# A change to a kernel

A Trainium2 kernel in raw Bass. Each change is traced through the code before it is run; then its result is given, and at the end why.

## The inputs

From the reference program:

~~~python
D_MODEL = 1024
BATCH = 1
SEQ = 256
DEPTH = 2
DEC_BATCH = 1
DEC_SEQ = 64
PAST_LEN = 512
CHUNK = 64
Q_BLOCK = 128
N_MIXERS = 2
N_DIFF_LAYERS = (DEPTH + 1) // 2
N_FOX_LAYERS = DEPTH // 2
DIFF_HEADS = 8
DIFF_HD = D_MODEL // (2 * DIFF_HEADS)
FOX_HEADS = 16
FOX_HD = D_MODEL // FOX_HEADS
N_GROUPS = 4
EXPERTS_PER_GROUP = 4
N_EXPERTS = N_GROUPS * EXPERTS_PER_GROUP
TOP_K_IN_GROUP = 2
D_EXPERT = 512
EPS = 1e-6
NEG_INF = -1e30
kernel_name = 'hybrid_diff_fox_hmoe_stream_step'
~~~

The reference program's inputs, by name, type and shape:

~~~text
x_prompt: float32 [1, 256, 1024]
x_sample: float32 [1, 64, 1024]
cache_diff_k: float32 [1, 1, 512, 8, 128]
cache_diff_v: float32 [1, 1, 512, 8, 128]
cache_fox_k: float32 [1, 1, 512, 16, 64]
cache_fox_v: float32 [1, 1, 512, 16, 64]
cache_fox_logf: float32 [1, 1, 512, 16]
norm_mix: float32 [2, 1024]
norm_ffn: float32 [2, 1024]
diff_w_in: float32 [1, 1024, 3072]
diff_w_out: float32 [1, 1024, 1024]
diff_q_norm: float32 [1, 64]
diff_k_norm: float32 [1, 64]
diff_lambda_q1: float32 [1, 64]
diff_lambda_k1: float32 [1, 64]
diff_lambda_q2: float32 [1, 64]
diff_lambda_k2: float32 [1, 64]
diff_subln: float32 [1, 128]
fox_w_in: float32 [1, 1024, 4112]
fox_b_f: float32 [1, 16]
fox_w_out: float32 [1, 1024, 1024]
fox_q_norm: float32 [1, 64]
fox_k_norm: float32 [1, 64]
moe_w_group: float32 [2, 1024, 4]
moe_b_group: float32 [2, 4]
moe_w_expert: float32 [2, 1024, 16]
moe_b_expert: float32 [2, 16]
moe_w_gate: float32 [2, 16, 1024, 512]
moe_w_up: float32 [2, 16, 1024, 512]
moe_w_down: float32 [2, 16, 512, 1024]
~~~

## The kernel

This version passes the check below. Parts that the changes do not touch are left out, as marked.

~~~python
from contextlib import ExitStack
import math
import numpy as np
import concourse.bass as bass
from concourse import mybir
F32 = mybir.dt.float32
F32R = mybir.dt.float32r
I32 = mybir.dt.int32
ALU = mybir.AluOpType
ACT = mybir.ActivationFunctionType
AX = mybir.AxisListType.X
P = 128
D = 1024
SEQ, DEC, PAST = 256, 64, 512
TILES = 3
TOK = TILES * P
KB = D // P
HD = 64
PAIRS = D // P
FOX_HEADS = 16
GROUPS, PER_GROUP, EXPERTS = 4, 4, 16
F = 512
EPS = 1e-6
SCALE = HD ** -0.5
CHUNK = 64
CAP = 64
LAMBDA_INIT = 0.8 - 0.6 * math.exp(0.0)
ROWS = [128, 128, 64]
PTILES = PAST // P
SMALL = 9
RAW, HI, EXTRA = 6, 4, 5
SLOTS = RAW + HI + EXTRA
UNIT = 2048
IN_BLOCKS = [6, 8]
OUT_BLOCKS = D // F
MPAIRS = EXPERTS // 2
GSLOTS = PER_GROUP * CAP
DT_BANK = [4, 7]
BACK = [5, 3, 0]
C_ID, C_IOTA, C_TRI, C_BEFORE, C_AFTER, C_ONE = (i * P for i in range(6))
C_VALID = 6 * P
C_PRIO = C_VALID + TILES
C_WIDTH = C_PRIO + EXPERTS + 1
KEYS = [128, 256, 576]
BCOL = [0, 128, 384]
BIAS = 960
# ... lines 47 to 68 left out
def plan():
    tenant, uses = [0] * SLOTS, [0] * SLOTS
    count = [0, 0]
    ins, outs, moe = [], [], []
    def place(slot, end):
        U = Unit()
        U.n, U.slot, U.end = count[0], slot, end
        U.free = tenant[slot]
        uses[slot] += 1
        U.arrivals = 16 * uses[slot]
        tenant[slot] = end
        count[0] += 1
        return U
    for l in range(2):
        units = []
        for q in range(2 * IN_BLOCKS[l] + 2 * OUT_BLOCKS):
            U = place(q % RAW, count[0] + 1)
# ... lines 86 to 107 left out
IN, OUT, MOE = plan()
def build(nc, A):
    with ExitStack() as ctx:
        S = lambda name: ctx.enter_context(nc.semaphore(name))
        start = (nc.sbuf_base + 63) // 32 * 32
        at = [start]
        def sb(name, shape, dt=F32, offset=None):
            size = (int(np.prod(shape[1:])) * 4 + 31) // 32 * 32
            if offset is None:
                offset = at[0]
                at[0] += size
            return nc.alloc_sbuf_tensor_at(name, shape, dt, offset=offset)
# ... lines 120 to 127 left out
        ident = cst[:, C_ID:C_ID + P]
        iota = cst[:, C_IOTA:C_IOTA + P]
        tri = cst[:, C_TRI:C_TRI + P]
        before = cst[:, C_BEFORE:C_BEFORE + P]
        after = cst[:, C_AFTER:C_AFTER + P]
# ... lines 133 to 136 left out
        gain_at = at[0]
# ... lines 138 to 167 left out
        region = at[0]
# ... lines 169 to 202 left out
        top = at[0]
        at[0] = region
        h2T = sb("h2T", [P, KB, TOK])
        xT = sb("xT", [P, KB, GSLOTS], offset=region)
        y_hi = sb("y_hi", [P, D], F32R, offset=region + 8 * D)
        pick = sb("pick", [P, TILES, GSLOTS], F32R)
        pickT = sb("pickT", [P, 2, TILES, P], F32R)
        hidT = sb("hidT", [P, 4, P])
        r_ = sb("router", [P, 800])
# ... lines 212 to 217 left out
        h2_lo = sb("h2_lo", [P, TILES, D], F32R, offset=h_at)
        h2_hi = sb("h2_hi", [P, TILES, D], F32R, offset=qk_at)
# ... lines 220 to 223 left out
        def rt(*shape):
            n = int(np.prod(shape))
            ap = r_[:, rcol[0]:rcol[0] + n]
            rcol[0] += n
            if len(shape) == 2:
                ap = ap.rearrange("p (a b) -> p a b", a=shape[0])
            return ap
# ... lines 231 to 235 left out
        ps = ctx.enter_context(nc.psum_tensor("ps", [P, 8, 512], F32))
# ... lines 237 to 246 left out
        def link(eng, which, ins):
            chain[which] += 1
            s = dve_chain if which == "dve" else pool_chain
            ins.then_inc(s, 1)
            eng.wait_ge(s, chain[which])
        per_layer = dict(
# ... lines 253 to 256 left out
            mixed=24, dT_done=24, dT_copied=24, pv_done=24, o_done=24, o_zeroed=1, o_sqd=24, o_r=24, o_normed=24, o_tr=6,
            o_hi=6, o_lo=6, out_done=4, low_out_moved=2, x_mid=6,
            sq1=3, rstd1=3, h_ready1=3, tr1=6, ev1=6, h2hi=3, h2lo=3, logits=1, logit_sb=2, gexp=2, selected=1, ranks=2,
            routed=1, pick_ready=4, gathered=16, x_act=8, x_dve=8, pT_done=8, pickT_ready=8, slot_gated=8, silu_done=8,
            hid_done=8, hT_done=8, hT_copied=8, y0_done=16, y_hi=16, y_lo=16, back_done=24, x_added=24)
        L = {name: S(name) for name in per_layer}
        BEFORE = [{name: l * n for name, n in per_layer.items()} for l in range(2)]
        OV = [{name: S(f"{name}{l}") for name in ("flag_ready", "over_load", "over_used", "over_act", "over_hid", "over_tr",
# ... lines 265 to 268 left out
        W_IN = [A["diff_w_in"][0], A["fox_w_in"][0]]
        W_OUT = [A["diff_w_out"][0], A["fox_w_out"][0]]
        K_CACHE = [A["cache_diff_k"].rearrange("a b s h d -> (a b s) (h d)"), A["cache_fox_k"].rearrange("a b s h d -> (a b s) (h d)")]
        V_CACHE = [A["cache_diff_v"].rearrange("a b s h d -> (a b s) (h d)"), A["cache_fox_v"].rearrange("a b s h d -> (a b s) (h d)")]
        K_OUT = [[A[n].rearrange("a b s h d -> (a b s) (h d)") for n in ("new_diff_k_prompt", "new_diff_k_sample")],
                 [A[n].rearrange("a b s h d -> (a b s) (h d)") for n in ("new_fox_k_prompt", "new_fox_k_sample")]]
        V_OUT = [[A[n].rearrange("a b s h d -> (a b s) (h d)") for n in ("new_diff_v_prompt", "new_diff_v_sample")],
# ... lines 276 to 278 left out
        def token_rows(prompt, sample, t):
            return prompt[t * P:(t + 1) * P, :] if t < 2 else sample[0:DEC, :]
        def items():
            for j in range(3 * PAIRS):
                yield j, j // 3, j % 3
        def new_keys_T(j, l):
            if l == 0:
                return ps[0:DEC, DT_BANK[j % 2], 4 * DEC:5 * DEC]
            return ps[0:DEC, 5, 0:P]
        def hi_part(dst, i):
            t, half = divmod(i, 2)
            n, ks = ROWS[t], slice(4 * half, 4 * half + 4)
            return dst[:, ks, t * P:t * P + n], ps[:, i, :].rearrange("p (k n) -> p k n", k=4)[:, :, 0:n]
        def lo_part(dst_hi, dst_lo, i):
            t, half = divmod(i, 2)
            ks = slice(4 * half, 4 * half + 4)
            if t < 2:
                return dst_lo[:, ks, t * P:(t + 1) * P]
            return dst_hi[:, ks, 2 * P + DEC:3 * P]
        def in_kind(b):
            return "qqkkvvgg"[b]
        def acc(b, t):
            return ps[:, 3 * (b % 2) + t, :]
        def src_proj(w, b, half):
            return w[half * 512:(half + 1) * 512, b * F:(b + 1) * F].rearrange("(k p) n -> p k n", p=P)
        def src_moe(l, e, kind, half):
            name = {"g": "moe_w_gate", "u": "moe_w_up", "d": "moe_w_down"}[kind]
            w = A[name][l]
            w = w[bass.ds(e, 1), :, :]
            return w.rearrange("e (p h k) n -> p (e h) (k n)", p=P, h=2)[:, half, :]
        def wait_sum(eng, B, name, units, b, t):
            if t < TILES - 1:
                eng.wait_ge(L[name], B[name] + 2 * b + t + 1)
            else:
                eng.wait_ge(units_used, units[2 * b + 1].end)
        def buffer(slot):
            if slot < RAW:
                return w_raw[:, slot, :]
            return w_more[:, slot - RAW, :] if slot < RAW + HI else w_extra[slot - RAW - HI][:, :]
        def couple(l, i, kind, half):
            return MOE[l][6 * i + 2 * "gud".index(kind) + half]
        def matrix_end(l, i, kind):
            return couple(l, i, kind, 1)[1].end
        OVER_SLOTS = [RAW + HI + i for i in range(EXTRA)] + [4]
        block = ctx.enter_context(nc.Block())
        @block.sync
        def _(sp):
            for t in range(TILES):
                sp.dma_start(x[0:ROWS[t], t, :], token_rows(x_p, x_s, t)).then_inc(x_loaded[t], 16)
            sp.dma_start(gain[:, 0, :], A["norm_mix"][0, :].partition_broadcast(P)).then_inc(gain_loaded[0][0], 16)
            sp.dma_start(ident, A["c_consts"][:, C_ID:C_ID + P]).then_inc(ident_loaded, 16)
            def load_unit(U, src, shape=None):
                if U.free:
                    sp.wait_ge(units_used, U.free)
                dst = buffer(U.slot)
                sp.dma_start(dst if shape is None else dst.rearrange("p (k n) -> p k n", n=shape), src).then_inc(raw_ready[U.slot], 16)
            def load_in(l, blocks):
                for b in blocks:
                    if l == 0 and b == 1:
                        sp.dma_start(cst[:, C_ID + P:], A["c_consts"][:, C_ID + P:]).then_inc(const_loaded, 16)
                    for half in range(2):
                        load_unit(IN[l][2 * b + half], src_proj(W_IN[l], b, half), F)
            def load_experts(l):
                attention_over = False
                for i in range(MPAIRS):
                    for kind in "gud":
                        for half in range(2):
                            for j, U in enumerate(couple(l, i, kind, half)):
                                if U.slot >= RAW + HI and not attention_over:
                                    attention_over = True
                                    sp.wait_ge(L["pv_done"], BEFORE[l]["pv_done"] + 3 * PAIRS)
                                    sp.wait_ge(L["v_stored"], BEFORE[l]["v_stored"] + 16 * TILES)
                                load_unit(U, src_moe(l, 2 * i + j, kind, half))
# ... lines 352 to 373 left out
        def _(pool):
# ... lines 375 to 399 left out
            def rms(B, squares, done):
                for t in range(TILES):
                    ts = slice(t, t + 1)
                    pool.wait_ge(L[squares], B[squares] + t + 1)
                    link(pool, "pool", pool.tensor_scalar(mean[:, ts], ss[:, ts], 1.0 / D, EPS, ALU.mult, ALU.add))
                    pool.tensor_tensor(rstd[:, ts], mean[:, ts], neghalf[:, 0:1], ALU.pow).then_inc(L[done], 1)
            for l in range(2):
                B = BEFORE[l]
# ... lines 408 to 415 left out
                def load_keys(p):
                    cols = slice(p * P, (p + 1) * P)
                    if p >= 2:
                        pool.wait_ge(L["past_tr"], B["past_tr"] + p - 1)
                    pool.dma_start(k_past[:, p % 2, :, :], K_CACHE[l][:, cols].rearrange("(i p) n -> p i n", p=P)).then_inc(L[f"k_loaded{p % 2}"], 16)
                def load_values(p):
                    cols = slice(p * P, (p + 1) * P)
                    if p >= 2:
                        pool.wait_ge(L["pv_done"], B["pv_done"] + 3 * (p - 2) + 3)
                    pool.dma_start(v_past[:, p % 2, :, :], V_CACHE[l][:, cols].rearrange("(i p) n -> p i n", p=P)).then_inc(L[f"v_loaded{p % 2}"], 16)
# ... lines 426 to 462 left out
                def head_rms(c0, c1):
                    m, r = ms[0][:, c0:c1], rr[0][:, c0:c1]
                    k = (1.0 - LAMBDA_INIT) ** 2
                    pool.wait_ge(L["o_sqd"], B["o_sqd"] + c1)
                    link(pool, "pool", pool.tensor_scalar(m, m, 1.0 / (P * k), EPS / k, ALU.mult, ALU.add))
                    pool.tensor_tensor(r, m, neghalf[:, 0:c1 - c0], ALU.pow).then_inc(L["o_r"], c1 - c0)
# ... lines 469 to 493 left out
        def _(act):
            A_ = nc.scalar.activation
            def split_hi(U):
                act.wait_ge(raw_ready[U.slot], U.arrivals)
                if U.hfree:
                    act.wait_ge(units_used, U.hfree)
                A_(w_hi[:, U.hslot, :], w_raw[:, U.slot, :], ACT.Copy).then_inc(hi_ready, 1)
            for l in range(2):
                B = BEFORE[l]
# ... lines 503 to 539 left out
                def alibi(p):
                    if p >= 2:
                        act.wait_ge(L["max_done"], B["max_done"] + 3 * (p - 2) + 3)
                    A_(bias[:, p % 2, :], dist[:, :], ACT.Copy, scale=2.0 ** -(p + 1)).then_inc(L["bias_ready"], 1)
# ... lines 544 to 588 left out
                def square_head(j, p, t):
                    act.wait_ge(L["o_done"], B["o_done"] + j + 1)
                    if j >= 2:
                        act.wait_ge(L["o_sqd"], B["o_sqd"] + j - 1)
                    A_(o_sq[:, j % 2, :], o[:, t, p * P:(p + 1) * P], ACT.Square, accum_out=ms[0][:, j:j + 1]).then_inc(L["o_sqd"], 1)
                def past_keys(p):
                    act.wait_ge(L["past_tr"], B["past_tr"] + p + 1)
                    A_(kT_past[:, p % 2, :], ps[:, 5, :], ACT.Copy).then_inc(L["past_ev"], 1)
                def exps(j, t):
                    act.wait_ge(L["neg_done"], B["neg_done"] + j + 1)
                    n = KEYS[t]
                    for c in range(2 if t < 2 else 1):
                        s = probs[:, j % 3, c * n:(c + 1) * n]
                        ins = A_(s, s, ACT.Exp, bias=nmx[:, j % 3, c:c + 1], scale=SCALE, accum_out=sm[:, j % 3, c:c + 1])
                    ins.then_inc(L["exp_done"], 1)
                def copy_dT(j, p, t):
                    act.wait_ge(L["dT_done"], B["dT_done"] + j + 1)
                    if j >= 2:
                        act.wait_ge(L["pv_done"], B["pv_done"] + j - 1)
                    bank, q = ps[:, DT_BANK[j % 2], :], (DEC if l == 0 else P)
                    if t < 2:
                        n = KEYS[t] * (1 if l == 0 else 2)
                        A_(dT[:, j % 2, 0:n], bank[:, 0:n], ACT.Copy).then_inc(L["dT_copied"], 1)
                    else:
                        A_(dT[:, j % 2, 0:4 * q], bank[:, 0:4 * q], ACT.Copy)
                        A_(dT[0:DEC, j % 2, 4 * q:5 * q], new_keys_T(j, l), ACT.Copy).then_inc(L["dT_copied"], 1)
                its = list(items())
                past_keys(0)
# ... lines 617 to 635 left out
                for i in range(2 * TILES):
                    t, half = divmod(i, 2)
                    act.wait_ge(L["o_tr"], B["o_tr"] + i + 1)
                    dst, src = hi_part(oT_hi, i)
                    A_(dst, src, ACT.Copy).then_inc(L["o_hi"], 1)
                def move_out(b):
                    wait_sum(act, B, "out_done", OUT[l], b, 2)
                    if b == 0:
                        act.wait_ge(L["v_stored"], B["v_stored"] + 16 * TILES)
                    A_(low_out[:, b, :], acc(b, 2)[DEC:P, :], ACT.Copy).then_inc(L["low_out_moved"], 1)
                split_hi(OUT[l][3])
                move_out(0)
# ... lines 648 to 657 left out
                for t in range(TILES):
                    for half in range(2):
                        i = 2 * t + half
                        act.wait_ge(L["tr1"], B["tr1"] + i + 1)
                        A_(h2T[:, 4 * half:4 * half + 4, t * P:(t + 1) * P], ps[:, i, :].rearrange("p (k n) -> p k n", k=4), ACT.Copy).then_inc(L["ev1"], 1)
                for t in range(TILES):
                    A_(h2_hi[:, t, :], h2[:, t, :], ACT.Copy).then_inc(L["h2hi"], 1)
                act.wait_ge(L["logit_sb"], B["logit_sb"] + 1)
                A_(ge, gd, ACT.Exp).then_inc(L["gexp"], 1)
                act.wait_ge(L["logit_sb"], B["logit_sb"] + 2)
                A_(e2, dv, ACT.Exp).then_inc(L["gexp"], 1)
                def slots_T(g):
                    for q in (0, 2):
                        act.wait_ge(L["gathered"], B["gathered"] + 4 * g + q + 1)
                        A_(xT[:, 2 * q:2 * q + 2, :].rearrange("p k n -> p (k n)"), ps[:, 5, :], ACT.Copy).then_inc(L["x_act"], 1)
                def copy_pickT(i):
                    act.wait_ge(L["pT_done"], B["pT_done"] + i + 1)
                    A_(pickT[:, i % 2, :, :].rearrange("p t n -> p (t n)"), ps[:, 7, 64:448], ACT.Copy).then_inc(L["pickT_ready"], 1)
                def outputs_hi(i):
                    for c in range(2):
                        if c == 0:
                            act.wait_ge(L["y0_done"], B["y0_done"] + 2 * i + 2)
                        else:
                            act.wait_ge(units_used, matrix_end(l, i, "d"))
                        A_(y_hi[:, c * F:(c + 1) * F], ps[:, 3 + c, :], ACT.Copy).then_inc(L["y_hi"], 1)
                slots_T(0)
                copy_pickT(0)
                for i in range(MPAIRS):
                    if i >= 1:
                        outputs_hi(i - 1)
                        act.wait_ge(L["hT_done"], B["hT_done"] + i)
                    act.wait_ge(units_used, matrix_end(l, i, "g"))
                    A_(hid[:, :], ps[:, 0, :], ACT.Silu).then_inc(L["silu_done"], 1)
                    act.wait_ge(L["hT_done"], B["hT_done"] + i + 1)
                    A_(hidT[:, :, :].rearrange("p k n -> p (k n)"), ps[:, 2, :], ACT.Copy).then_inc(L["hT_copied"], 1)
                    if i + 1 < MPAIRS:
                        copy_pickT(i + 1)
                    if i % 2 == 1 and i + 1 < MPAIRS:
                        slots_T((i + 1) // 2)
                outputs_hi(MPAIRS - 1)
                act.wait_ge(OV[l]["flag_ready"], 1)
                flag_v = act.value_load(flag[0:1, 0:1])
                with act.If(flag_v > 0):
                    for i in range(2 * TILES):
                        t, half = divmod(i, 2)
                        act.wait_ge(OV[l]["over_h2tr"], i + 1)
                        A_(h2T[:, 4 * half:4 * half + 4, t * P:(t + 1) * P], ps[:, i, :].rearrange("p (k n) -> p k n", k=4), ACT.Copy).then_inc(OV[l]["over_h2T"], 1)
                    with act.Fori(0, EXPERTS) as e:
                        for t in range(TILES):
                            act.wait_ge(OV[l]["over_used"], e * 18 + 18 + 6 * t + 2)
                            A_(hid[:, :], ps[:, 0, :], ACT.Silu).then_inc(OV[l]["over_act"], 1)
                            act.wait_ge(OV[l]["over_tr"], e * TILES + t + 1)
                            A_(hidT[:, :, :].rearrange("p k n -> p (k n)"), ps[:, 2, :], ACT.Copy).then_inc(OV[l]["over_ht"], 1)
                            act.wait_ge(OV[l]["over_x"], e * TILES + t + 1)
        @block.tensor
        def _(pe):
            mm, tr = nc.tensor.matmul, nc.tensor.transpose
            def split_mm(out, a_hi, a_lo, b_hi, b_lo, start, stop):
                mm(out, a_hi, b_hi, start=start, stop=False)
                mm(out, a_hi, b_lo, start=False, stop=False)
                return mm(out, a_lo, b_hi, start=False, stop=stop)
            def stay_busy(bank, n):
                for _ in range(n):
                    mm(ps[:, bank, 0:256], ident, cst[:, 0:256], start=True, stop=True)
            def unit_parts(U, n):
                hi = w_hi[:, U.hslot, :].rearrange("p (k n) -> p k n", n=n)
                lo = w_lo[:, U.slot, :].rearrange("p (k n) -> p k n", n=n)
                return hi, lo
            def every(src, k, n):
                return src.rearrange("p (q k) -> p k q", k=n)[:, k, :]
            def transposes(B, src, ready, done, counts=(1, 2, 3), tiles=range(TILES), spread=False):
                for i in range(2 * tiles[0], 2 * tiles[-1] + 2):
                    t, half = divmod(i, 2)
                    pe.wait_ge(L[ready], B[ready] + counts[t])
                    for k in range(4):
                        c = (4 * half + k) * P
                        block = every(src[:, t, :], 4 * half + k, KB) if spread else src[:, t, c:c + P]
                        ins = tr(ps[:, i, k * P:(k + 1) * P], block, ident)
                    ins.then_inc(L[done], 1)
            def project(B, units, b, a_hi, a_lo, low, done, free, last_transposes):
                for half in range(2):
                    U = units[2 * b + half]
# ... lines 740 to 761 left out
            for l in range(2):
                B = BEFORE[l]
                transposes(B, h, "h_ready0", "tr0", tiles=(0, 1))
                def last_in():
                    transposes(B, h, "h_ready0", "tr0", tiles=(2,))
# ... lines 767 to 793 left out
                def free_in(b, t):
                    if b >= 2 and t == 2:
                        pe.wait_ge(L["low_added"], B["low_added"] + b - 1)
                    elif b >= 2:
                        if in_kind(b - 2) in "qk":
                            pe.wait_ge(L["qk_n1"], B["qk_n1"] + 3 * (b - 2) + t + 1)
                        else:
                            pe.wait_ge(L["v_copied"], B["v_copied"] + 3 * (b - 6) + t + 1)
                def transpose_qk(b):
                    for t in range(TILES):
                        i = 3 * b + t
                        pe.wait_ge(L["qk_normed"], B["qk_normed"] + i + 1)
                        if i >= 2:
                            pe.wait_ge(L["qk_evac"], B["qk_evac"] + i - 1)
                        elif l == 1:
                            pe.wait_ge(fox["off_lo"], 2)
                        n = ROWS[t]
                        for k in range(4):
                            ins = tr(ps[:, 6 + i % 2, k * P:k * P + n], qk[0:n, b % 2, t, k * P:(k + 1) * P], ident[0:n, 0:n])
                        ins.then_inc(L["qk_tr"], 1)
# ... lines 814 to 822 left out
                def past_keys(p):
                    pe.wait_ge(L[f"k_loaded{p % 2}"], B["k_loaded0"] + 16 * (p // 2 + 1))
                    if p == 0:
                        pe.wait_ge(L["low_added"], B["low_added"] + IN_BLOCKS[l])
                    else:
                        pe.wait_ge(L["past_ev"], B["past_ev"] + p)
                        if l == 1 and p >= 2:
                            pe.wait_ge(L["dT_copied"], B["dT_copied"] + 3 * (p - 2) + 3)
                    for i in range(PTILES):
                        ins = tr(ps[:, 5, i * P:(i + 1) * P], k_past[:, p % 2, i, :], ident)
                    ins.then_inc(L["past_tr"], 1)
                def offsets(out, head, n, width, a, stop=True):
                    if width == P:
                        sel = ident_r[0:FOX_HEADS, head:head + 1].to_broadcast([FOX_HEADS, P])
                    else:
                        sel = pick_heads[:, head // 2, :]
                    mm(out, sel, off_hi[:, a:a + n], start=False, stop=False)
                    return mm(out, sel, off_lo[:, a:a + n], start=False, stop=True)
# ... lines 841 to 934 left out
                def last_out():
                    transposes(B, o, o_ready, "o_tr", counts=last_items, tiles=(2,))
# ... lines 937 to 957 left out
                    ins = mm(ps[:, 2, 0:16], ones, sel[:, t, :], start=(t == 0), stop=(t == TILES - 1))
                ins.then_inc(L["ranks"], 1)
                pe.wait_ge(L["h2lo"], B["h2lo"] + TILES)
                def gather(g):
                    pe.wait_ge(L["pick_ready"], B["pick_ready"] + g + 1)
                    if g >= 1:
                        pe.wait_ge(L["x_added"], B["x_added"] + 3 * (2 * g - 2) + 1)
                    for q in range(4):
                        if q == 2:
                            pe.wait_ge(L["x_act"], B["x_act"] + 2 * g + 1)
                        if q == 3:
                            pe.wait_ge(L["x_dve"], B["x_dve"] + 2 * g + 1)
                        for k in range(2):
                            out = ps[:, 5 + q % 2, k * GSLOTS:(k + 1) * GSLOTS]
                            for t in range(TILES):
                                mm(out, every(h2_hi[:, t, :], 2 * q + k, KB), pick[:, t, :], start=(t == 0), stop=False)
                                ins = mm(out, every(h2_lo[:, t, :], 2 * q + k, KB), pick[:, t, :], start=False, stop=(t == TILES - 1))
                        ins.then_inc(L["gathered"], 1)
                def slots(i):
                    cols = slice(i % 2 * P, i % 2 * P + P)
                    if i == 0:
                        pe.wait_ge(L["routed"], B["routed"] + 1)
                    else:
                        pe.wait_ge(L["slot_gated"], B["slot_gated"] + i)
                    for t in range(TILES):
                        mm(ps[:, 7, 448:480], pick[:, t, cols], gates_hl[:, t, :], start=(t == 0), stop=(t == TILES - 1))
                    for t in range(TILES):
                        ins = tr(ps[:, 7, 64 + t * P:64 + (t + 1) * P], pick[:, t, cols].bitcast(F32), ident)
                    ins.then_inc(L["pT_done"], 1)
                def into(i, kind, bank):
                    for half in range(2):
                        pair = couple(l, i, kind, half)
                        for U in pair:
                            pe.wait_ge(raw_ready[U.slot], U.arrivals)
                        for k in range(4):
                            kb = 4 * half + k
                            for j, U in enumerate(pair):
                                c = i % 2 * P + j * CAP
                                ins = mm(ps[j * CAP:(j + 1) * CAP, bank, :], xT[:, kb, c:c + CAP], buffer(U.slot)[:, k * F:(k + 1) * F],
                                         start=(kb == 0), stop=(kb == KB - 1))
                                if k == 3:
                                    ins.then_inc(units_used, 1)
                def down(i):
                    pe.wait_ge(L["hT_copied"], B["hT_copied"] + i + 1)
                    for half in range(2):
                        pair = couple(l, i, "d", half)
                        for U in pair:
                            pe.wait_ge(raw_ready[U.slot], U.arrivals)
                        for n in range(4):
                            c, k = (n % 2, n // 2) if half == 0 else (n // 2, n % 2)
                            fb = 2 * half + k
                            for j, U in enumerate(pair):
                                ins = mm(ps[j * CAP:(j + 1) * CAP, 3 + c, :], hidT[:, fb, j * CAP:(j + 1) * CAP],
                                         buffer(U.slot)[:, k * D + c * F:k * D + (c + 1) * F], start=(fb == 0), stop=(fb == 3))
                                if n == 3:
                                    ins.then_inc(units_used, 1)
                                elif half == 1 and n == 1:
                                    ins.then_inc(L["y0_done"], 1)
                def back(i, tiles):
                    for t in tiles:
                        for c in range(2):
                            pe.wait_ge(L["y_lo"], B["y_lo"] + 2 * i + (c + 1 if t == 0 else 2))
                            cs = slice(c * F, (c + 1) * F)
                            out = ps[:, BACK[t] + c, :]
                            mm(out, pickT[:, i % 2, t, :], y_hi[:, cs], start=True, stop=False)
                            ins = mm(out, pickT[:, i % 2, t, :], y_lo[:, cs], start=False, stop=True)
                        ins.then_inc(L["back_done"], 1)
                gather(0)
                slots(0)
                for i in range(MPAIRS):
                    if i % 2 == 0:
                        pe.wait_ge(L["x_act"], B["x_act"] + i + 2)
                        pe.wait_ge(L["x_dve"], B["x_dve"] + i + 2)
                    if i >= 1:
                        pe.wait_ge(L["silu_done"], B["silu_done"] + i)
                    if i >= 2:
                        pe.wait_ge(L["x_added"], B["x_added"] + 3 * (i - 1))
                    into(i, "g", 0)
                    if i >= 1:
                        pe.wait_ge(L["hid_done"], B["hid_done"] + i)
                    into(i, "u", 1)
                    if i >= 1:
                        pe.wait_ge(L["pickT_ready"], B["pickT_ready"] + i)
                        back(i - 1, (0, 1))
                        pe.wait_ge(L["hT_copied"], B["hT_copied"] + i)
                    pe.wait_ge(L["hid_done"], B["hid_done"] + i + 1)
                    for k in range(4):
                        ins = tr(ps[:, 2, k * P:(k + 1) * P], every(hid[:, :], k, 4), ident)
                    ins.then_inc(L["hT_done"], 1)
                    if i >= 1:
                        back(i - 1, (2,))
                    if i + 1 < MPAIRS:
                        if i % 2 == 0:
                            slots(i + 1)
                        else:
                            pe.wait_ge(L["pick_ready"], B["pick_ready"] + (i + 1) // 2 + 1)
                            slots(i + 1)
                            gather((i + 1) // 2)
                    if i >= 1:
                        pe.wait_ge(L["x_added"], B["x_added"] + 3 * (i - 1) + 2)
                    down(i)
                pe.wait_ge(L["pickT_ready"], B["pickT_ready"] + MPAIRS)
                back(MPAIRS - 1, range(TILES))
                pe.wait_ge(OV[l]["flag_ready"], 1)
# ... lines 1062 to 1095 left out
        def _(dve):
            v = nc.vector
            def split_lo(U):
                dve.wait_ge(hi_ready, U.p + 1)
                v.tensor_tensor(w_lo[:, U.slot, :], w_raw[:, U.slot, :], w_hi[:, U.hslot, :].bitcast(F32), ALU.subtract).then_inc(lo_ready, 1)
            def norm(B, rstd_name, which, l, dst, done, tiles=range(TILES)):
                for t in tiles:
                    dve.wait_ge(L[rstd_name], B[rstd_name] + t + 1)
                    v.scalar_tensor_tensor(dst[:, t, :], x[:, t, :], rstd[:, t:t + 1], gain[:, which, :], ALU.mult, ALU.mult).then_inc(L[done], 1)
            v.memset(x[DEC:P, 2, :], 0.0).then_inc(x_padded, 1)
            for l in range(2):
                B = BEFORE[l]
# ... lines 1108 to 1121 left out
                if l == 1:
                    v.tensor_copy(pick_heads[:, :, :].rearrange("h p (c n) -> h (p c) n", c=2),
                                  ident[0:FOX_HEADS, 0:FOX_HEADS].unsqueeze(2).to_broadcast([FOX_HEADS, FOX_HEADS, DEC])).then_inc(fox["heads_ready"], 1)
                    dve.wait_ge(fox["wf_hi"], 1)
                    v.tensor_tensor(w_f_lo[:, :, :], w_f[:, :, :], w_f_hi[:, :, :].bitcast(F32), ALU.subtract).then_inc(fox["wf_lo"], 1)
# ... lines 1127 to 1146 left out
                def offsets_lo():
                    dve.wait_ge(fox["off_hi"], 1)
                    v.scalar_tensor_tensor(off_lo[:, 0:320], ps[0:FOX_HEADS, 7, 0:320], -1.0 / SCALE, off_hi[:, 0:320].bitcast(F32),
                                           ALU.mult, ALU.subtract).then_inc(fox["off_lo"], 1)
                    dve.wait_ge(fox["off_hi"], 2)
                    v.scalar_tensor_tensor(off_lo[:, 320:832], ps[0:FOX_HEADS, 6, 0:512], 1.0 / SCALE, off_hi[:, 320:832].bitcast(F32),
                                           ALU.mult, ALU.subtract).then_inc(fox["off_lo"], 1)
                def add_low(b):
                    dve.wait_ge(L["low_moved"], B["low_moved"] + b + 1)
                    low = low_rows[:, b % 2, :]
                    v.tensor_tensor(low, low, acc(b, 2)[0:DEC, :], ALU.add).then_inc(L["low_added"], 1)
# ... lines 1158 to 1262 left out
                def norm_head(j, p, t):
                    dve.wait_ge(L["o_r"], B["o_r"] + j + 1)
                    vw = o[:, t, p * P:(p + 1) * P]
                    v.scalar_tensor_tensor(vw, vw, rr[0][:, j:j + 1], subln[:, :], ALU.mult, ALU.mult).then_inc(L["o_normed"], 1)
# ... lines 1267 to 1289 left out
                def add_out(b, t):
                    wait_sum(dve, B, "out_done", OUT[l], b, t)
                    n = ROWS[t]
                    xs = x[0:n, t, b * F:(b + 1) * F]
                    ins = v.tensor_tensor(xs, xs, acc(b, t)[0:n, :], ALU.add)
                    if t == 2:
                        link(dve, "dve", ins)
                        dve.wait_ge(L["low_out_moved"], B["low_out_moved"] + b + 1)
                        ins = v.tensor_tensor(xs, xs, low_out[:, b, :], ALU.add)
                    ins.then_inc(L["x_mid"], 1)
# ... lines 1300 to 1310 left out
                def low_parts(t):
                    dve.wait_ge(L["h2hi"], B["h2hi"] + t + 1)
                    v.tensor_tensor(h2_lo[:, t, :], h2[:, t, :], h2_hi[:, t, :].bitcast(F32), ALU.subtract).then_inc(L["h2lo"], 1)
                low_parts(0)
                low_parts(1)
                K = lambda ins: link(dve, "dve", ins)
                wide = lambda ap, n: ap.unsqueeze(2).to_broadcast([P, 3, n])
                def first_of(dst, vals, top_, scratch, best, n):
                    K(v.tensor_tensor(scratch, vals, wide(top_, n), ALU.is_equal))
                    K(v.tensor_tensor(scratch, scratch, prio[:, EXPERTS - n:EXPERTS].unsqueeze(1).to_broadcast([P, 3, n]), ALU.mult))
                    K(v.tensor_reduce(best, scratch, AX, ALU.max))
                    K(v.tensor_tensor(dst, scratch, wide(best, n), ALU.is_equal))
# ... lines 1323 to 1340 left out
                def build_pick(g):
                    if g >= 1:
                        dve.wait_ge(L["pT_done"], B["pT_done"] + 2 * g)
                    at_ = pos[:, :, PER_GROUP * g:PER_GROUP * (g + 1)].unsqueeze(3).to_broadcast([P, TILES, PER_GROUP, CAP])
                    slot = iota[:, 0:CAP].unsqueeze(1).unsqueeze(1).to_broadcast([P, TILES, PER_GROUP, CAP])
                    v.tensor_tensor(pick[:, :, :].rearrange("p t (e n) -> p t e n", n=CAP), at_, slot, ALU.is_equal).then_inc(L["pick_ready"], 1)
                dve.wait_ge(L["selected"], B["selected"] + 1)
                dve.wait_ge(L["ranks"], B["ranks"] + 1)
# ... lines 1349 to 1351 left out
                K(v.tensor_reduce(total, ps[:, 2, 0:16], AX, ALU.max))
                v.tensor_scalar(flag[0:1, 0:1], total[0:1, :], float(CAP), None, ALU.is_gt).then_inc(OV[l]["flag_ready"], 1)
                dve.wait_ge(L["gexp"], B["gexp"] + 1)
                K(v.tensor_reduce(gsum, ge, AX, ALU.add))
# ... lines 1356 to 1363 left out
                K(v.tensor_tensor(gate16, t16, t16b, ALU.add))
                K(v.tensor_copy(gates_hl[:, :, 0:EXPERTS], gate16))
                v.tensor_tensor(gates_hl[:, :, EXPERTS:2 * EXPERTS], gate16, gates_hl[:, :, 0:EXPERTS].bitcast(F32), ALU.subtract).then_inc(L["routed"], 1)
                def slots_T(g):
                    for q in (1, 3):
                        dve.wait_ge(L["gathered"], B["gathered"] + 4 * g + q + 1)
                        v.tensor_copy(xT[:, 2 * q:2 * q + 2, :].rearrange("p k n -> p (k n)"), ps[:, 6, :]).then_inc(L["x_dve"], 1)
                def take_gates(i):
                    dve.wait_ge(L["pickT_ready"], B["pickT_ready"] + i + 1)
                    both = ps[:, 7, 448:480].rearrange("p (a e) -> p e a", a=2)
                    for j in range(2):
                        rows = slice(j * CAP, (j + 1) * CAP)
                        ins = v.tensor_reduce(slot_gate[rows, i % 2:i % 2 + 1], both[rows, 2 * i + j, :], AX, ALU.add)
                    ins.then_inc(L["slot_gated"], 1)
                def outputs_lo(i):
                    for c in range(2):
                        dve.wait_ge(L["y_hi"], B["y_hi"] + 2 * i + c + 1)
                        cs = slice(c * F, (c + 1) * F)
                        v.tensor_tensor(y_lo[:, cs], ps[:, 3 + c, :], y_hi[:, cs].bitcast(F32), ALU.subtract).then_inc(L["y_lo"], 1)
                def add_back(i):
                    for t in range(TILES):
                        dve.wait_ge(L["back_done"], B["back_done"] + 3 * i + t + 1)
                        v.tensor_tensor(x[:, t, :], x[:, t, :], ps[:, BACK[t]:BACK[t] + 2, :].rearrange("p b n -> p (b n)"), ALU.add).then_inc(L["x_added"], 1)
                slots_T(0)
                take_gates(0)
                for i in range(MPAIRS):
                    if i >= 1:
                        outputs_lo(i - 1)
                    if i % 2 == 1 and i + 1 < MPAIRS:
                        build_pick((i + 1) // 2)
                    dve.wait_ge(units_used, matrix_end(l, i, "u"))
                    dve.wait_ge(L["silu_done"], B["silu_done"] + i + 1)
                    dve.wait_ge(L["slot_gated"], B["slot_gated"] + i + 1)
                    v.scalar_tensor_tensor(hid[:, :], hid[:, :], slot_gate[:, i % 2:i % 2 + 1], ps[:, 1, :], ALU.mult, ALU.mult).then_inc(L["hid_done"], 1)
                    if i >= 1:
                        add_back(i - 1)
                    if i + 1 < MPAIRS:
                        take_gates(i + 1)
                    if i % 2 == 1 and i + 1 < MPAIRS:
                        slots_T((i + 1) // 2)
                outputs_lo(MPAIRS - 1)
                add_back(MPAIRS - 1)
                dve.wait_ge(OV[l]["flag_ready"], 1)
                flag_v = dve.value_load(flag[0:1, 0:1])
                kept = chain["dve"]
                with dve.If(flag_v > 0):
                    v.tensor_scalar(t16, pos, float(CAP), None, ALU.is_gt).then_inc(OV[l]["over_done"], 1)
                    dve.wait_ge(OV[l]["over_done"], 1)
                    v.tensor_tensor(over_gate[:, :, :], gate16, t16, ALU.mult).then_inc(OV[l]["over_done"], 1)
                    for t in range(TILES):
                        v.tensor_tensor(h2[:, t, :], h2_hi[:, t, :].bitcast(F32), h2_lo[:, t, :].bitcast(F32), ALU.add).then_inc(OV[l]["over_h2"], 1)
                    with dve.Fori(0, EXPERTS) as e:
                        dve.wait_ge(OV[l]["over_done"], e + 2)
# ... lines 1417 to 1428 left out
_OUT_SHAPES = [
# ... lines 1430 to 1437 left out
def kernel(**inputs):
# ... lines 1439 to 1444 left out
    for name, a in host.items():
        arrays[f"in_{name}"] = a
        aps[name] = nc.dram_tensor(f"in_{name}", a.shape, mybir.dt.from_np(a.dtype), kind="ExternalInput").ap()
    for name, shape in _OUT_SHAPES:
        aps[name] = nc.dram_tensor(f"out_{name}", shape, F32, kind="ExternalOutput").ap()
# ... lines 1450 to 1453 left out
~~~

## The check

Each version is built for the chip and then run in the instruction-level simulator with its race detector on. The run must end, and the outputs must be finite and agree with the reference within bounds. A version can fail by a data race, a semaphore race, a deadlock, NaN or inf, wrong values, a read of memory that it has not written, or a refusal by the build. The simulator fills memory that was never written with NaN and refuses most reads of bytes that still belong to an earlier tile.

## Change 1, to the kernel above

~~~diff
--- before.py
+++ after.py
@@ -36,7 +36,7 @@
 MPAIRS = EXPERTS // 2
 GSLOTS = PER_GROUP * CAP
 DT_BANK = [4, 7]
-BACK = [5, 3, 0]
+BACK = [3, 0, 5]
 C_ID, C_IOTA, C_TRI, C_BEFORE, C_AFTER, C_ONE = (i * P for i in range(6))
 C_VALID = 6 * P
 C_PRIO = C_VALID + TILES
@@ -203,8 +203,9 @@
         top = at[0]
         at[0] = region
         h2T = sb("h2T", [P, KB, TOK])
-        xT = sb("xT", [P, KB, GSLOTS], offset=region)
+        xT = sb("xT", [P, 2, KB, P], offset=region)
         y_hi = sb("y_hi", [P, D], F32R, offset=region + 8 * D)
+        x_slots = sb("x_slots", [P, D], offset=gain_at + 4 * D)
         pick = sb("pick", [P, TILES, GSLOTS], F32R)
         pickT = sb("pickT", [P, 2, TILES, P], F32R)
         hidT = sb("hidT", [P, 4, P])
@@ -257,7 +258,7 @@
             mixed=24, dT_done=24, dT_copied=24, pv_done=24, o_done=24, o_zeroed=1, o_sqd=24, o_r=24, o_normed=24, o_tr=6,
             o_hi=6, o_lo=6, out_done=4, low_out_moved=2, x_mid=6,
             sq1=3, rstd1=3, h_ready1=3, tr1=6, ev1=6, h2hi=3, h2lo=3, logits=1, logit_sb=2, gexp=2, selected=1, ranks=2,
-            routed=1, pick_ready=4, gathered=16, x_act=8, x_dve=8, pT_done=8, pickT_ready=8, slot_gated=8, silu_done=8,
+            routed=1, pick_ready=4, gathered=16, slots_act=8, slots_dve=8, slots_tr=16, x_act=8, x_dve=8, pT_done=8, pickT_ready=8, slot_gated=8, silu_done=8,
             hid_done=8, hT_done=8, hT_copied=8, y0_done=16, y_hi=16, y_lo=16, back_done=24, x_added=24)
         L = {name: S(name) for name in per_layer}
         BEFORE = [{name: l * n for name, n in per_layer.items()} for l in range(2)]
@@ -666,10 +667,12 @@
                 A_(ge, gd, ACT.Exp).then_inc(L["gexp"], 1)
                 act.wait_ge(L["logit_sb"], B["logit_sb"] + 2)
                 A_(e2, dv, ACT.Exp).then_inc(L["gexp"], 1)
-                def slots_T(g):
-                    for q in (0, 2):
-                        act.wait_ge(L["gathered"], B["gathered"] + 4 * g + q + 1)
-                        A_(xT[:, 2 * q:2 * q + 2, :].rearrange("p k n -> p (k n)"), ps[:, 5, :], ACT.Copy).then_inc(L["x_act"], 1)
+                def copy_slots(i):
+                    act.wait_ge(L["gathered"], B["gathered"] + 2 * i + 1)
+                    A_(x_slots[:, 0:F], ps[:, 5, :], ACT.Copy).then_inc(L["slots_act"], 1)
+                def slots_T(i):
+                    act.wait_ge(L["slots_tr"], B["slots_tr"] + 2 * i + 1)
+                    A_(xT[:, i % 2, 0:4, :].rearrange("p k n -> p (k n)"), ps[:, 5, :], ACT.Copy).then_inc(L["x_act"], 1)
                 def copy_pickT(i):
                     act.wait_ge(L["pT_done"], B["pT_done"] + i + 1)
                     A_(pickT[:, i % 2, :, :].rearrange("p t n -> p (t n)"), ps[:, 7, 64:448], ACT.Copy).then_inc(L["pickT_ready"], 1)
@@ -680,6 +683,7 @@
                         else:
                             act.wait_ge(units_used, matrix_end(l, i, "d"))
                         A_(y_hi[:, c * F:(c + 1) * F], ps[:, 3 + c, :], ACT.Copy).then_inc(L["y_hi"], 1)
+                copy_slots(0)
                 slots_T(0)
                 copy_pickT(0)
                 for i in range(MPAIRS):
@@ -688,12 +692,13 @@
                         act.wait_ge(L["hT_done"], B["hT_done"] + i)
                     act.wait_ge(units_used, matrix_end(l, i, "g"))
                     A_(hid[:, :], ps[:, 0, :], ACT.Silu).then_inc(L["silu_done"], 1)
+                    if i + 1 < MPAIRS:
+                        copy_slots(i + 1)
+                        slots_T(i + 1)
                     act.wait_ge(L["hT_done"], B["hT_done"] + i + 1)
                     A_(hidT[:, :, :].rearrange("p k n -> p (k n)"), ps[:, 2, :], ACT.Copy).then_inc(L["hT_copied"], 1)
                     if i + 1 < MPAIRS:
                         copy_pickT(i + 1)
-                    if i % 2 == 1 and i + 1 < MPAIRS:
-                        slots_T((i + 1) // 2)
                 outputs_hi(MPAIRS - 1)
                 act.wait_ge(OV[l]["flag_ready"], 1)
                 flag_v = act.value_load(flag[0:1, 0:1])
@@ -958,21 +963,26 @@
                     ins = mm(ps[:, 2, 0:16], ones, sel[:, t, :], start=(t == 0), stop=(t == TILES - 1))
                 ins.then_inc(L["ranks"], 1)
                 pe.wait_ge(L["h2lo"], B["h2lo"] + TILES)
-                def gather(g):
-                    pe.wait_ge(L["pick_ready"], B["pick_ready"] + g + 1)
-                    if g >= 1:
-                        pe.wait_ge(L["x_added"], B["x_added"] + 3 * (2 * g - 2) + 1)
-                    for q in range(4):
-                        if q == 2:
-                            pe.wait_ge(L["x_act"], B["x_act"] + 2 * g + 1)
-                        if q == 3:
-                            pe.wait_ge(L["x_dve"], B["x_dve"] + 2 * g + 1)
-                        for k in range(2):
-                            out = ps[:, 5 + q % 2, k * GSLOTS:(k + 1) * GSLOTS]
-                            for t in range(TILES):
-                                mm(out, every(h2_hi[:, t, :], 2 * q + k, KB), pick[:, t, :], start=(t == 0), stop=False)
-                                ins = mm(out, every(h2_lo[:, t, :], 2 * q + k, KB), pick[:, t, :], start=False, stop=(t == TILES - 1))
+                def gather(i):
+                    pe.wait_ge(L["pick_ready"], B["pick_ready"] + i // 2 + 1)
+                    if i >= 3:
+                        pe.wait_ge(L["x_added"], B["x_added"] + 3 * (i - 2))
+                    elif i >= 1:
+                        pe.wait_ge(L["x_act"], B["x_act"] + i)
+                        pe.wait_ge(L["x_dve"], B["x_dve"] + i)
+                    cols = slice(i % 2 * P, i % 2 * P + P)
+                    for c in range(2):
+                        for t in range(TILES):
+                            mm(ps[:, 5 + c, :], pick[:, t, cols], h2_hi[:, t, c * F:(c + 1) * F], start=(t == 0), stop=False)
+                            ins = mm(ps[:, 5 + c, :], pick[:, t, cols], h2_lo[:, t, c * F:(c + 1) * F], start=False, stop=(t == TILES - 1))
                         ins.then_inc(L["gathered"], 1)
+                def transpose_slots(i):
+                    pe.wait_ge(L["slots_act"], B["slots_act"] + i + 1)
+                    pe.wait_ge(L["slots_dve"], B["slots_dve"] + i + 1)
+                    for c in range(2):
+                        for k in range(4):
+                            ins = tr(ps[:, 5 + c, k * P:(k + 1) * P], every(x_slots[:, :], 4 * c + k, KB), ident)
+                        ins.then_inc(L["slots_tr"], 1)
                 def slots(i):
                     cols = slice(i % 2 * P, i % 2 * P + P)
                     if i == 0:
@@ -992,8 +1002,7 @@
                         for k in range(4):
                             kb = 4 * half + k
                             for j, U in enumerate(pair):
-                                c = i % 2 * P + j * CAP
-                                ins = mm(ps[j * CAP:(j + 1) * CAP, bank, :], xT[:, kb, c:c + CAP], buffer(U.slot)[:, k * F:(k + 1) * F],
+                                ins = mm(ps[j * CAP:(j + 1) * CAP, bank, :], xT[:, i % 2, kb, j * CAP:(j + 1) * CAP], buffer(U.slot)[:, k * F:(k + 1) * F],
                                          start=(kb == 0), stop=(kb == KB - 1))
                                 if k == 3:
                                     ins.then_inc(units_used, 1)
@@ -1023,38 +1032,41 @@
                             ins = mm(out, pickT[:, i % 2, t, :], y_lo[:, cs], start=False, stop=True)
                         ins.then_inc(L["back_done"], 1)
                 gather(0)
+                transpose_slots(0)
                 slots(0)
                 for i in range(MPAIRS):
-                    if i % 2 == 0:
-                        pe.wait_ge(L["x_act"], B["x_act"] + i + 2)
-                        pe.wait_ge(L["x_dve"], B["x_dve"] + i + 2)
+                    pe.wait_ge(L["x_act"], B["x_act"] + i + 1)
+                    pe.wait_ge(L["x_dve"], B["x_dve"] + i + 1)
                     if i >= 1:
                         pe.wait_ge(L["silu_done"], B["silu_done"] + i)
                     if i >= 2:
-                        pe.wait_ge(L["x_added"], B["x_added"] + 3 * (i - 1))
+                        pe.wait_ge(L["x_added"], B["x_added"] + 3 * (i - 2) + 2)
                     into(i, "g", 0)
+                    if i + 1 < MPAIRS:
+                        gather(i + 1)
                     if i >= 1:
                         pe.wait_ge(L["hid_done"], B["hid_done"] + i)
                     into(i, "u", 1)
                     if i >= 1:
                         pe.wait_ge(L["pickT_ready"], B["pickT_ready"] + i)
-                        back(i - 1, (0, 1))
+                        back(i - 1, (0,))
                         pe.wait_ge(L["hT_copied"], B["hT_copied"] + i)
+                    if i + 1 < MPAIRS:
+                        transpose_slots(i + 1)
                     pe.wait_ge(L["hid_done"], B["hid_done"] + i + 1)
                     for k in range(4):
                         ins = tr(ps[:, 2, k * P:(k + 1) * P], every(hid[:, :], k, 4), ident)
                     ins.then_inc(L["hT_done"], 1)
                     if i >= 1:
+                        back(i - 1, (1,))
+                    if i + 1 < MPAIRS:
+                        slots(i + 1)
+                    if i >= 1:
+                        if i + 1 < MPAIRS:
+                            pe.wait_ge(L["x_act"], B["x_act"] + i + 2)
+                            pe.wait_ge(L["x_dve"], B["x_dve"] + i + 2)
                         back(i - 1, (2,))
-                    if i + 1 < MPAIRS:
-                        if i % 2 == 0:
-                            slots(i + 1)
-                        else:
-                            pe.wait_ge(L["pick_ready"], B["pick_ready"] + (i + 1) // 2 + 1)
-                            slots(i + 1)
-                            gather((i + 1) // 2)
-                    if i >= 1:
-                        pe.wait_ge(L["x_added"], B["x_added"] + 3 * (i - 1) + 2)
+                        pe.wait_ge(L["x_added"], B["x_added"] + 3 * (i - 1) + 1)
                     down(i)
                 pe.wait_ge(L["pickT_ready"], B["pickT_ready"] + MPAIRS)
                 back(MPAIRS - 1, range(TILES))
@@ -1364,10 +1376,12 @@
                 K(v.tensor_tensor(gate16, t16, t16b, ALU.add))
                 K(v.tensor_copy(gates_hl[:, :, 0:EXPERTS], gate16))
                 v.tensor_tensor(gates_hl[:, :, EXPERTS:2 * EXPERTS], gate16, gates_hl[:, :, 0:EXPERTS].bitcast(F32), ALU.subtract).then_inc(L["routed"], 1)
-                def slots_T(g):
-                    for q in (1, 3):
-                        dve.wait_ge(L["gathered"], B["gathered"] + 4 * g + q + 1)
-                        v.tensor_copy(xT[:, 2 * q:2 * q + 2, :].rearrange("p k n -> p (k n)"), ps[:, 6, :]).then_inc(L["x_dve"], 1)
+                def copy_slots(i):
+                    dve.wait_ge(L["gathered"], B["gathered"] + 2 * i + 2)
+                    v.tensor_copy(x_slots[:, F:D], ps[:, 6, :]).then_inc(L["slots_dve"], 1)
+                def slots_T(i):
+                    dve.wait_ge(L["slots_tr"], B["slots_tr"] + 2 * i + 2)
+                    v.tensor_copy(xT[:, i % 2, 4:8, :].rearrange("p k n -> p (k n)"), ps[:, 6, :]).then_inc(L["x_dve"], 1)
                 def take_gates(i):
                     dve.wait_ge(L["pickT_ready"], B["pickT_ready"] + i + 1)
                     both = ps[:, 7, 448:480].rearrange("p (a e) -> p e a", a=2)
@@ -1380,10 +1394,11 @@
                         dve.wait_ge(L["y_hi"], B["y_hi"] + 2 * i + c + 1)
                         cs = slice(c * F, (c + 1) * F)
                         v.tensor_tensor(y_lo[:, cs], ps[:, 3 + c, :], y_hi[:, cs].bitcast(F32), ALU.subtract).then_inc(L["y_lo"], 1)
-                def add_back(i):
-                    for t in range(TILES):
+                def add_back(i, tiles):
+                    for t in tiles:
                         dve.wait_ge(L["back_done"], B["back_done"] + 3 * i + t + 1)
                         v.tensor_tensor(x[:, t, :], x[:, t, :], ps[:, BACK[t]:BACK[t] + 2, :].rearrange("p b n -> p (b n)"), ALU.add).then_inc(L["x_added"], 1)
+                copy_slots(0)
                 slots_T(0)
                 take_gates(0)
                 for i in range(MPAIRS):
@@ -1391,18 +1406,24 @@
                         outputs_lo(i - 1)
                     if i % 2 == 1 and i + 1 < MPAIRS:
                         build_pick((i + 1) // 2)
+                    if i + 1 < MPAIRS:
+                        copy_slots(i + 1)
                     dve.wait_ge(units_used, matrix_end(l, i, "u"))
                     dve.wait_ge(L["silu_done"], B["silu_done"] + i + 1)
                     dve.wait_ge(L["slot_gated"], B["slot_gated"] + i + 1)
                     v.scalar_tensor_tensor(hid[:, :], hid[:, :], slot_gate[:, i % 2:i % 2 + 1], ps[:, 1, :], ALU.mult, ALU.mult).then_inc(L["hid_done"], 1)
                     if i >= 1:
-                        add_back(i - 1)
+                        add_back(i - 1, (0,))
+                    if i + 1 < MPAIRS:
+                        slots_T(i + 1)
+                    if i >= 1:
+                        add_back(i - 1, (1,))
                     if i + 1 < MPAIRS:
                         take_gates(i + 1)
-                    if i % 2 == 1 and i + 1 < MPAIRS:
-                        slots_T((i + 1) // 2)
+                    if i >= 1:
+                        add_back(i - 1, (2,))
                 outputs_lo(MPAIRS - 1)
-                add_back(MPAIRS - 1)
+                add_back(MPAIRS - 1, range(TILES))
                 dve.wait_ge(OV[l]["flag_ready"], 1)
                 flag_v = dve.value_load(flag[0:1, 0:1])
                 kept = chain["dve"]
~~~

### Trace

1. Diff, hunk by hunk.
- `BACK` goes from [5, 3, 0] to [3, 0, 5]: tile 0 uses banks 3-4, tile 1 banks 0-1, tile 2 banks 5-6.
- `xT` becomes [P, 2, KB, P] at `region`. `x_slots` [P, D] is new, at `gain_at + 4 * D`.
- `slots_act` (8), `slots_dve` (8) and `slots_tr` (16) are new semaphores.
- ScalarE: `copy_slots` (bank 5 to `x_slots[:, 0:F]`) and a per-pair `slots_T(i)`, both placed after Silu.
- TensorE: `gather(i)` per pair into banks 5 and 6, `transpose_slots(i)`, and new indexing of `xT` in `into`.
- TensorE loop: new waits, `back` split three ways, and `slots(i + 1)` moved ahead of `back(i - 1, (2,))`.
- VectorE: `copy_slots`, `slots_T(i)`, and `add_back` split by tile.

2. Space. The old `xT` takes 8*256*4 = 8192 bytes and the new one 2*8*128*4 = 8192, so `y_hi` at region + 8192 still starts right behind it. `x_slots` adds no allocation. It aliases the bytes 4096 past `gain_at`, apparently `gain[:, 1, :]`. The allocation and the reload of that gain are in left-out lines, so no verdict rests on them.

3. Does the gather keep the same values? The output is `pick.T @ h2`: rows are 128 slots and columns 512 features, one full bank. Both operands are F32R in SBUF. The transposes take `every(x_slots[:, :], 4 * c + k, KB)`, that is features 8p + kb, which is the order the old gather wrote. These strided columns span both halves of `x_slots`, and both `slots_act` and `slots_dve` are waited for at i+1. `into` reads `xT[:, i % 2, kb, ...]`, written for kb 0-3 by ScalarE and 4-7 by VectorE. The values agree.

4. Counts. `gathered` rises 2 per gather, 16 in all. ScalarE waits for 2i+1 and VectorE for 2i+2. `slots_tr` is also 2 per pair, 16 in all. `slots_act`, `slots_dve`, `x_act` and `x_dve` are 8 each. All match `per_layer`.

5. Banks 5-6.
- `gather(1)` at i=0 waits for `x_act` 1 and `x_dve` 1, so `slots_T(0)` has read.
- `gather(2)` at i=1 waits for 2 and 2. No tile-2 `back` has run yet.
- `gather(3)` at i=2 waits for `x_added` 3, the read of `back(0, (2,))`.
- `gather(7)` at i=6 waits for 15, which is tile 2 of pair 4, written at i=5.
- `back(i - 1, (2,))` waits for `x_act` and `x_dve` at i+2, so `slots_T(i+1)` has emptied the banks. At i=7 there is no newer gather, and `x_act` 8 was waited for at the top.

6. Banks 0-1. `into(2, "g", 0)` waits for `x_added` 2, but tile 1 of pair 0 is the second add: 3*0+2 = 2 fits. At i=7 the wait is 17, tile 1 of pair 5. `back(i - 1, (1,))` follows the wait for `hid_done` i+1, and that instruction follows Silu and reads bank 1, so both banks have been read. Closed.

7. Banks 3-4. `back(0, (0,))` at c=0 waits for `y_lo` 1, and at c=1 for 2, so each bank's last reader is finished. `down(1)` waits for `x_added` 1, tile 0 of pair 0. For the final `back(7, range(TILES))`, `y_lo` 15 comes from VectorE after all of `add_back(6, ...)`, on a strictly FIFO queue. Closed.

8. Does anything deadlock at i=1? PE `gather(2)` needs `pick_ready` 2. VectorE reaches `build_pick(1)` after `outputs_lo(0)`, which needs `down(0)`, already issued; its wait for `pT_done` 2 is met by `slots(1)` at i=0. `transpose_slots(2)` needs `copy_slots(2)` on both engines: ScalarE reaches it after Silu(1), VectorE before its wait for the u matrix. ScalarE `slots_T(2)` needs `slots_tr` 5, from PE before `hT_done` 2. VectorE `slots_T(2)` needs `add_back(0, (0,))`, whose `back_done` 1 precedes. No cycle appears.

9. `x_slots` and `xT` reuse. `copy_slots(i+1)` waits on a gather issued after `transpose_slots(i)`. The Trainium skill's TensorE page states that matmuls complete in program order, so the old reads are over. `slots_T(i+1)` overwrites the half used by `into(i-1, ...)`, also earlier on PE. Likewise `build_pick(1)` waits for `pT_done` 2, after `gather(1)` and the transposes of pair 1.

10. Does `pickT` survive the move of `slots(i + 1)`? It has two halves. At i=1 the old order was `back(0, (2,))`, then `slots(2)`; so `pT_done` 3 implied that every read of `pickT[:, 0]` was complete. The new order is `back(0, (1,))`, `slots(2)`, the waits for `x_act` 3 and `x_dve` 3, then `back(0, (2,))`, which reads `pickT[:, 0, 2, :]`.

11. On ScalarE at i=1, `copy_pickT(2)` waits only for `act.wait_ge(L["pT_done"], B["pT_done"] + 3)` and writes `pickT[:, 0, :, :]`, all three tiles. Before it stand Silu(1), `copy_slots(2)`, `slots_T(2)`, the wait for `hT_done` 2 and the copy to `hidT`. None waits for `back_done` 3.

12. Could PE's extra waits order them the other way? `x_act` 3 is raised by ScalarE's `slots_T(2)`, before `copy_pickT(2)`, so it shows nothing about that copy. `x_dve` 3 comes from VectorE before `take_gates(2)`. Thus the write by `copy_pickT(2)` and the four matmuls of `back(0, (2,))` are unordered in both directions. `slots(2)` signals exactly when both may start. If the copy lands first, tile 2 is scattered with pair 2's pick against pair 0's outputs.

13. Other trips: at i=2, `copy_pickT(3)` writes half 1 while `back(1, (2,))` reads it; the same holds up to i=6. At i=0 there is no `back`, and at i=7 no `slots`. `slot_gate` has two columns: `take_gates(i+1)` waits for `pickT_ready` i+2, which ScalarE raises after its wait for `hT_done` i+1, and PE raises that after its wait for `hid_done` i+1, the hid multiply of pair i, so its reuse is unaffected.

14. Bank 7 under the moved `slots(2)`: the wait for `slot_gated` 2 follows `pickT_ready` 2, so both readers of pair 1 are done. Only the SBUF side is exposed.

15. Forecast: the bank hand-overs, counts and waits hold, with no deadlock found. The fault is `pickT`, whose protection came from issuing `back(i - 1, (2,))` before `slots(i + 1)`. It lacks ordering on every schedule from layer 0, i=1, so the race detector should report it ahead of any output comparison. Wrong values rank second, since they depend on timing. The unseen gain reload ranks last.

Verdict before the run: it fails with a data race (chance of passing: 4 in 100).

### Result

The version failed with a data race.

~~~text
RaceCondition: Single-core race (core 0)
WRITE(pickT_110) without proper synchronization with prior op READ(pickT_110) which is PE instruction #1056, but this WRITE is only synchronized with PE instructions through #1052.
Prior Instruction I-3507 :  PE Matmult out=[dt.float32@ps_set+3072:[[4096, 128], [1, 512]]] in=[dt.float32r@y_lo_121_set+512:[[1024, 128], [1, 512]], dt.float32r@pickT_110_set+256:[[768, 128], [1, 128]]] start_tensor_calc=False stop_tensor_calc=True tile_size=(128, 128) tile_position=(0, 0)  update:S[back_done]++1
Current Instruction I-1439 : ACT Activation wait:S[pT_done]>=3 out=[dt.float32r@pickT_110_set:[[768, 128], [1, 384]]] in=[dt.float32@ps_set+3648:[[4096, 128], [1, 384]], 0, 1, 0] func=ActivationFunctionType.Copy  update:S[pickT_ready]++1
  Fil
~~~

## Trying a fix

Steps 10 to 12 found this: I-1439, `copy_pickT(2)` behind `pT_done` 3, overwrites `pickT_110` read by PE #1056 of `back(0, (2,))`; synchronization stops at #1052. `copy_pickT` must await `back_done` 3, generally 3 * (i - 1). Waiting there keeps `slots(i + 1)` early.

~~~diff
--- before.py
+++ after.py
@@ -676,4 +676,6 @@
                 def copy_pickT(i):
                     act.wait_ge(L["pT_done"], B["pT_done"] + i + 1)
+                    if i >= 2:
+                        act.wait_ge(L["back_done"], B["back_done"] + 3 * (i - 1))
                     A_(pickT[:, i % 2, :, :].rearrange("p t n -> p (t n)"), ps[:, 7, 64:448], ACT.Copy).then_inc(L["pickT_ready"], 1)
                 def outputs_hi(i):
~~~

`copy_pickT(i)` now follows all three tiles of pair i - 2, for i from 2 to 7 in both layers. The new wait adds no cycle: `back(i - 2, (2,))` needs `x_act` and `x_dve` i + 1, both raised without that copy, and `hT_copied` is raised before it. No semaphore count or allocation changes. The main remaining risk is the unseen reload of `gain`, which may meet `x_slots`. A pass is likely. Chance of passing: 82 in 100.

The patched version passed the check.

The run confirms that the wait for `back_done` closes the race, and that no other fault shows in the check; the patched version was not run on a chip. The patch cures the fault and adds only the order needed. It gives up the overlap of `copy_pickT(i + 1)` with `back(i - 1, (2,))`. Issuing `slots(i + 1)` after that `back` is another place to mend. The forecast's doubt about the `gain` reload guessed at left-out lines.

## Why change 1 failed

The rule is in the Trainium skill's TensorE page: matmuls start and complete in program order, so an increment covers what was issued before it and nothing after. In the passing kernel `back(i - 1, (2,))` stood before `slots(i + 1)`, so `pT_done` also covered those reads of `pickT`. A chip is exposed too: the engines meet only through semaphores, and an early copy would feed pair 2's pick to pair 0's outputs. Whether the copy wins there is not run.

The trace in hindsight. The forecast was right, and by the real cause. Steps 10 to 12 decided it, and they hold. Step 2's "apparently `gain[:, 1, :]`" was a guess resting on left-out lines, and the trace hung no verdict on it. The patched version keeps the `x_slots` alias, the bank hand-overs of steps 5 to 7 and the counts of step 4, so the simulator's check accepts those; for a chip they remain not run.

To carry over. When an instruction that signals another engine is moved ahead of other work on its queue, list every buffer whose reuse rested on that signal, and check that the reads and writes of it now issued after the signal are covered by some other wait.
